# A change to a kernel

A Trainium2 kernel in Tile for eight cores. Each change is traced through the code before it is run; then its result is given, and at the end why.

## The inputs

From the reference program:

~~~python
D_MODEL = 1024
BATCH = 1
SEQ = 256
DEPTH = 1
HG_HEADS = 4
HG_DK = 128
HG_DV = 128
HG_W = HG_HEADS * HG_DV
HG_CHUNK = 64
HG_F_MIN = 1e-6
DA_HEADS = 4
DA_DQK = 64
DA_DV = 2 * DA_DQK
DA_W = DA_HEADS * DA_DV
DA_QBLOCK = 128
MASK_VALUE = -1e30
RW_HEADS = 8
RW_DH = 64
RW_W = RW_HEADS * RW_DH
RW_LORA_W = 64
RW_LORA_A = 64
RW_LORA_G = 128
RW_IN_SIZES = (RW_W, RW_W, RW_W, RW_LORA_W, RW_LORA_A, RW_LORA_G)
RW_IN_W = 1792
RW_GN_EPS = 64e-5
IN_SIZES = (HG_HEADS * HG_DK, HG_HEADS * HG_DK, HG_W, HG_W,
            DA_HEADS * 2 * DA_DQK, DA_HEADS * 2 * DA_DQK, DA_W, RW_IN_W)
IN_W = 5376
N_BRANCH = 3
MIX_W = HG_W + DA_W + RW_W
N_EXPERTS = 16
N_GROUPS = 4
EXPERTS_PER_GROUP = 4
TOP_K = 2
D_EXPERT = 512
ALPHA = (2.0 * DEPTH) ** 0.25
BETA = (8.0 * DEPTH) ** -0.25
LN_EPS = 1e-5
RMS_EPS = 1e-6
kernel_name = "hybrid_hgrn2_diffattn_rwkv7_groupmoe_deepnorm"
_drawn_inputs = setup_float32
def setup_float32(seed: int = 0) -> dict:
    key = jax.random.key(0)
    ks = iter(jax.random.split(key, 40))
    L, D = DEPTH, D_MODEL
    def nrm(shape, std):
        return std * jax.random.normal(next(ks), shape, jnp.float32)
    return {
        "x": nrm((BATCH, SEQ, D), 1.0),
        "c": nrm((BATCH, D), 1.0),
        "w_ada": nrm((L, D, 6 * D), 0.5 * D ** -0.5),
        "b_ada": nrm((L, 6 * D), 0.02),
        "w_in": nrm((L, D, IN_W), D ** -0.5),
        "hg_lb_logits": nrm((L, HG_HEADS * HG_DK), 1.0),
        "hg_norm_g": 1.0 + nrm((L, HG_DV), 0.02),
        "da_lambda": nrm((L, 4, DA_DQK), 0.1),
        "da_subln_g": 1.0 + nrm((L, DA_DV), 0.02),
        "rw_mu": jax.random.uniform(next(ks), (L, RW_IN_W), jnp.float32),
        "rw_w0": -1.0 + nrm((L, RW_W), 0.5),
        "rw_w_up": nrm((L, RW_LORA_W, RW_W), 0.1),
        "rw_a0": nrm((L, RW_W), 0.1),
        "rw_a_up": nrm((L, RW_LORA_A, RW_W), RW_LORA_A ** -0.5),
        "rw_g_up": nrm((L, RW_LORA_G, RW_W), RW_LORA_G ** -0.5),
        "rw_k_k": 0.85 + nrm((L, RW_W), 0.02),
        "rw_k_a": 1.0 + nrm((L, RW_W), 0.02),
        "rw_r_k": nrm((L, RW_HEADS, RW_DH), 0.1),
        "rw_gn_g": 1.0 + nrm((L, RW_W), 0.02),
        "rw_gn_b": nrm((L, RW_W), 0.02),
        "w_merge": nrm((L, N_BRANCH, D, D), D ** -0.5),
        "b_merge": nrm((L, N_BRANCH, D), 0.02),
        "w_branch": nrm((L, MIX_W, D), BETA * HG_W ** -0.5),
        "w_out": nrm((L, D, D), BETA * D ** -0.5),
        "ln_g": 1.0 + nrm((L, 2, D), 0.02),
        "ln_b": nrm((L, 2, D), 0.02),
        "w_router": nrm((D, N_EXPERTS), D ** -0.5),
        "router_bias": nrm((N_EXPERTS,), 0.01),
        "w_exp_gate": nrm((L, N_EXPERTS, D, D_EXPERT), D ** -0.5),
        "w_exp_up": nrm((L, N_EXPERTS, D, D_EXPERT), D ** -0.5),
        "w_exp_down": nrm((L, N_EXPERTS, D_EXPERT, D), BETA * D_EXPERT ** -0.5),
    }
def setup_float32(seed=0):
    import zlib
    import numpy as np
    out = dict(_drawn_inputs(seed))
    spreads = {}
    factors = {'hg_norm_g': 3.818,
     'da_lambda': 2.688,
     'da_subln_g': 3.991,
     'rw_k_k': 8.0,
     'rw_k_a': 3.735,
     'rw_gn_g': 8.0,
     'rw_gn_b': 8.0,
     'b_merge': 4.056}
    for name, (base, spread) in spreads.items():
        noise = np.random.default_rng([zlib.crc32(name.encode()), seed]).standard_normal(out[name].shape)
        drawn = base * np.exp(spread * noise) if base else spread * noise
        out[name] = __import__('jax').numpy.asarray(drawn.astype(out[name].dtype))
    for name, factor in factors.items():
        out[name] = (out[name] * factor).astype(out[name].dtype)
    return out
def setup_inputs():
    return {k: jnp.asarray(v).astype(jnp.bfloat16) for k, v in setup_float32(0).items()}
~~~

## The kernel

This version passes the check below. Parts that the changes do not touch are left out, as marked.

~~~python
import ml_dtypes
import numpy as np
import concourse.bass as bass
from concourse import mybir
BF = mybir.dt.bfloat16
F32 = mybir.dt.float32
F16 = mybir.dt.float16
ALU = mybir.AluOpType
ACTF = mybir.ActivationFunctionType
AX = mybir.AxisListType
GROUP = [list(range(8))]
ALPHA = 2.0 ** 0.25
KAPPA = float(np.exp(-0.5))
LEVELS = (64, 32, 16, 8, 4)
LN_EPS, RMS_EPS, GN_EPS, KK_EPS = 1e-5, 1e-6, 64e-5, 1e-12
NLF_MAX = float(-np.log(1e-6))
ECLIP = 1e15
ND = (6, 2)
FILL_ROUNDS = (1,)
def input_shard_spec():
    a8 = ("core_a", "core_b", "hbm")
    return {
# ... lines 23 to 35 left out
        "w_exp_gate": (None, a8, None, None),
        "w_exp_up": (None, a8, None, None),
        "w_exp_down": (None, a8, None, None),
    }
def _common_table():
    s = np.arange(128)[:, None]
    t = np.arange(128)[None, :]
    parts = [np.eye(128)]
    for hs in LEVELS:
        b = 2 * hs
        parts.append((s // b == t // b) & (t % b >= hs) & (s % b < hs))
    parts.append((s // 4 == t // 4) & (s <= t))
    parts.append(s < t)
    parts.append(s <= t)
    parts.append(s > t)
    rs = np.ones((128, 256))
    rs[:, 128] = 0.0
    parts.append(rs)
    return np.concatenate([np.asarray(p, np.float32) for p in parts], axis=1).astype(ml_dtypes.bfloat16)
def _core_table():
    out = np.zeros((8, 128, 528), np.float32)
    i = np.arange(128)[:, None]
    j = np.arange(128)[None, :]
    for c in range(8):
        h, half = c // 2, c % 2
        slope = 2.0 ** (-8.0 * (h + 1) / 4)
        d = i - j
        out[c, :, 0:128] = np.where(d >= 0, -8 * slope * d, -1e30)
        out[c, :, 128:256] = -8 * slope * (d + 128) if half else -1e30
        out[c, :, 264] = half
        out[c, 2 * c, 272:400] = 1.0
        out[c, 2 * c + 1, 400:528] = 1.0
    return out.astype(ml_dtypes.bfloat16)
def kernel(tc, ins, outs):
    nc = tc.nc
    V, S, G, T, SP = nc.vector, nc.scalar, nc.gpsimd, nc.tensor, nc.sync
    act = S.activation
    common = nc.inline_tensor(_common_table(), name="common_tab")
    percore = nc.inline_tensor(_core_table(), name="core_tab")
    dep = mybir.DependencyInfo(mybir.DependencyClass.Sync, mybir.DependencyReason.DATA)
    def after(i, j):
        tc.add_manual_dep(i.ins, j.ins.name, dep, reason="pace")
    with (
        tc.sbuf_pool(name="sb", bufs=1) as sb,
        tc.tile_pool(name="psum", bufs=4, space=bass.MemoryType.PSUM) as ps,
        nc.allow_low_precision("bf16 activations"),
        nc.allow_non_contiguous_dma("weight slices"),
    ):
        pools = [sb]
        phase1 = tc.sbuf_pool(name="phase1", bufs=1)
        phase2 = tc.sbuf_pool(name="phase2", bufs=1, reuse_waits="tile")
        keep = {}
        def hold(shape, dt, name):
            keep[name] = sb.tile(shape, dt, name=name)
        def st(shape, dt, name, tag=None):
            if name in keep:
                return keep[name]
            return pools[-1].tile(shape, dt, name=name, tag=tag or name)
        hold([128, 1536], BF, "ctab")
        hold([128, 528], BF, "ktab")
        hold([128, 128], F32, "ident_f")
        hold([128, 128], F16, "ident_h")
        for nm in ("pc", "npc", "omp", "mod", "modp"):
            hold([128, 48], F32, nm)
        hold([128, 8, 128], BF, "wb")
        hold([64, 8, 128], BF, "wbr")
        hold([128, 8, 1024], BF, "wo")
        hold([128, 8, 16], BF, "wr")
        hold([128, 8, 16], F32, "wrf")
        hold([128, 16], BF, "rbias")
        hold([128, 8, 512], BF, "wg0")
        hold([128, 8, 512], BF, "wu0")
        def slab(shape, name, tag):
            return sb.tile(shape, BF, name=name, tag=tag)
        hold([128, 128], BF, "ones_bf")
        hold([128, 128], F32, "ones_f")
        hold([128, 512], BF, "fill")
        hold([128, 3, 256], F32, "gate")
        hold([128, 8, 32], F32, "xTo")
        for nm in ("oDA", "oHG"):
            hold([128, 128], F16, nm)
            hold([128, 8, 128], F16, nm + "_r")
        hold([64, 256], F16, "oRW")
        hold([64, 8, 256], F16, "oRW_r")
        hold([128, 8, 32], F16, "mgR")
        hold([128, 8, 4, 32], BF, "uR0")
        hold([128, 8, 4, 32], BF, "uR1")
        hold([16, 8, 32], BF, "cR")
        for a, n in enumerate(ND):
            hold([128, 8, 32 * n], BF, "yR%d" % a)
        hold([32, 1024], BF, "lnb2")
        pools.append(phase1.__enter__())
        def pw(shape, dt, name):
            return ps.tile(shape, dt, name=name, tag="pw", bufs=4)
        def ph(shape, dt, name):
            return ps.tile(shape, dt, name=name, tag="ph", bufs=2)
        def pd(shape, dt, name):
            return ps.tile(shape, dt, name=name, tag="pd", bufs=2)
        def load_table(set_id):
            return S.add_instruction(mybir.InstLoadActFuncSet(act_func_set_id=set_id, name=nc.get_next_instruction_name(), engine=S.engine, ins=[], outs=[]))
        s1 = st([48, 128], BF, "s1")
        s0 = st([8, 128], BF, "s0")
        ctab = st([128, 1536], BF, "ctab")
        xt = st([128, 2, 1024], BF, "xt")
        slab_b = slab([128, 8192], "slab_b", "slabB")
        slab_a = slab([128, 8192], "slab_a", "slabA")
        wada1 = slab_b[:, 0:2048].rearrange("p (k c) -> p k c", k=8)
        wada2 = slab_b[:, 2048:6144].rearrange("p (k c) -> p k c", k=8)
        s2 = st([12, 128], BF, "s2")
        s3 = st([32, 128], BF, "s3")
        wup = st([128, 2, 64], BF, "wup")
        gup = st([128, 64], BF, "gup")
        w_rk = slab_b[:, 6144:7168].rearrange("p (k a q) -> p k a q", k=8, a=2)
        w_v = slab_b[:, 7168:7680].rearrange("p (k c) -> p k c", k=8)
        w_lo = st([128, 8, 256], BF, "w_lo")
        w_f = slab_a[:, 0:1024].rearrange("p (k c) -> p k c", k=8)
        w_q = slab_a[:, 1024:2048].rearrange("p (k c) -> p k c", k=8)
        w_oiv = slab_a[:, 2048:5120].rearrange("p (k c) -> p k c", k=8)
        w_dq = slab_a[:, 5120:6144].rearrange("p (k c) -> p k c", k=8)
        w_dk = slab_a[:, 6144:7168].rearrange("p (k c) -> p k c", k=8)
        ktab = st([128, 528], BF, "ktab")
        V.memset(s2[:], 0.0)
        eps = st([128, 3], F32, "eps")
        for q, e_ in enumerate((GN_EPS, RMS_EPS, RMS_EPS / (1.0 - (0.8 - 0.6)) ** 2)):
            V.memset(eps[:, q:q + 1], e_)
        V.memset(wup[:], 0.0)
        SP.dma_start(out=s0[:], in_=ins["c"][0].rearrange("(k p) -> k p", p=128))
        S.dma_start(out=ctab[:, 0:128], in_=common[:, 0:128])
        S.dma_start(out=xt[:, 1, :], in_=ins["x"][0, 128:256, :])
# ... lines 165 to 175 left out
        wav = ins["w_ada"][0].rearrange("(k p) c -> p k c", p=128)
        SP.dma_start(out=wada1, in_=wav[:, :, bass.ds(off256, 256)])
        SP.dma_start(out=xt[:, 0, :], in_=ins["x"][0, 0:128, :])
        pv = V.partition_id()
        hv = V.snap((pv % 2) * 128)
        win = ins["w_in"]
        def wslice(dst, base, n, off):
            return SP.dma_start(out=dst, in_=win[0, :, bass.ds(off + base, n)].rearrange("(k p) c -> p k c", p=128))
        SP.dma_start(out=s2[3:5, :], in_=ins["rw_mu"][0, 1536:1792].rearrange("(a p) -> a p", p=128))
        SP.dma_start(out=s2[5:6, :].rearrange("o (a q) -> o a q", a=2), in_=ins["rw_mu"][0:1, 0:1024].rearrange("o (a q) -> o a q", a=2)[:, :, bass.ds(off64, 64)])
# ... lines 186 to 188 left out
        SP.dma_start(out=wup[64:128, 1, :], in_=ins["rw_a_up"][0])
        SP.dma_start(out=gup[:], in_=ins["rw_g_up"][0])
        SP.dma_start(out=s3[0:16, :], in_=ins["ln_g"][0].rearrange("a (k p) -> (a k) p", p=128))
        SP.dma_start(out=s3[16:32, :], in_=ins["ln_b"][0].rearrange("a (k p) -> (a k) p", p=128))
        ident = ctab[:, 0:128]
        hgmask = ctab[:, 128:896].rearrange("p (l t) -> p l t", l=6)
        m2 = ctab[:, 896:1152].rearrange("p (a t) -> p a t", a=2)
        ml = ctab[:, 1152:1280]
        rst = ctab[:, 1280:1536]
        ones_bf = st([128, 128], BF, "ones_bf")
        V.memset(ones_bf[:], 1.0)
        fill = st([128, 512], BF, "fill")
        V.memset(fill[:], 1.0)
        def warm(n, gate_inst=None):
            d_ = pw([128, 512], F32, "fill_ps")
            for q in range(n):
                i_ = T.matmul(d_[:], ones_bf[:], fill[:], start=True, stop=True)
                if gate_inst is not None and q == 0:
                    after(i_, gate_inst)
        warm(4)
        ones_f = st([128, 128], F32, "ones_f")
        G.memset(ones_f[:], 1.0)
        ident_f = st([128, 128], F32, "ident_f")
        V.tensor_copy(ident_f[:], ident)
        ident_h = st([128, 128], F16, "ident_h")
        G.tensor_copy(ident_h[:], ident)
        c_ps = pd([128, 8], BF, "c_ps")
        T.transpose(c_ps[:], s0[:], ident[0:8, 0:8])
        warm(3)
        cb_ps = pd([128, 48], BF, "cb_ps")
        T.transpose(cb_ps[:], s1[:], ident[0:48, 0:48])
        cc_ = st([128, 8], F32, "cc_")
        V.tensor_copy(cc_[:], c_ps[:])
        cb = st([128, 48], F32, "cb")
        ce = st([128, 8], F32, "ce")
        act(ce[:], c_ps[:], ACTF.Exp, scale=-1.0)
        V.tensor_scalar(ce[:], ce[:], ECLIP, 1.0, ALU.min, ALU.add)
        V.reciprocal(ce[:], ce[:])
        V.tensor_tensor(ce[:], cc_[:], ce[:], ALU.mult)
        csil = st([128, 8, 2], BF, "csil")
        V.tensor_copy(csil[:, :, 0], ce[:])
        i_ = V.tensor_tensor(csil[:, :, 1], ce[:], csil[:, :, 0], ALU.subtract)
        after(V.tensor_copy(cb[:], cb_ps[:]), i_)
        mod = st([128, 48], F32, "mod")
        modp = st([128, 48], F32, "modp")
        modl_inst = []
        modl_mm = [None]
        pe_gate = []
        def pe_late(i, first):
            if first and pe_gate:
                after(i, pe_gate[-1])
            return i
        def modulation(w, nj, base, name):
            m_ps = (pw if nj > 2 else pd)([128, nj, 2], F32, name + "_ps")
            for j in range(nj):
                for k in range(8):
                    modl_mm[0] = pe_late(T.matmul(m_ps[:, j, :], w[:, k, 128 * j:128 * j + 128], csil[:, k, :], start=k == 0, stop=k == 7), j + k == 0)
            ml_ = st([128, nj], F32, name + "_l")
            modl_inst.append(V.tensor_reduce(ml_[:], m_ps[:], AX.X, ALU.add))
            mr_ = st([128, 8, nj], F32, name + "_r")
            with tc.collective(replica_groups=GROUP, shared_outs=[mr_[:]], sems=1) as cc:
                (rv,) = cc.sems
                inc = cc.remote_dma_broadcast_einops(mr_[:], ml_[:], remote_sem=rv, repeat="R p f -> S p R f")
                cc.wait_inc(rv, inc, acquire=[mr_[:]])
            sl = slice(base, base + 8 * nj)
            V.tensor_tensor(mod[:, sl], mr_[:].rearrange("p r j -> p (r j)"), cb[:, base:base + 8 * nj], ALU.add)
            modl_inst.append(V.tensor_scalar(modp[:, sl], mod[:, sl], 1.0, None, ALU.add))
        xT = st([128, 8, 256], BF, "xT")
        modulation(wada1, 2, 0, "mod1")
        for kk in range(2):
            xp = pd([128, 4, 256], BF, "xp")
            for b in range(4):
                k = 4 * kk + b
                for a in range(2):
                    T.transpose(xp[:, b, 128 * a:128 * a + 128], xt[:, a, 128 * k:128 * k + 128], ident)
            (V.tensor_copy if kk % 2 else S.copy)(xT[:, 4 * kk:4 * kk + 4, :], xp[:])
        gated = [
            SP.dma_start(out=w_rk[:, :, 0, :], in_=win[0, :, bass.ds(off64 + 3584, 64)].rearrange("(k p) c -> p k c", p=128)),
            SP.dma_start(out=w_rk[:, :, 1, :], in_=win[0, :, bass.ds(off64 + 4096, 64)].rearrange("(k p) c -> p k c", p=128)),
            wslice(w_v, 4608, 64, off64),
            SP.dma_start(out=ctab[:, 128:], in_=common[:, 128:]),
            wslice(w_f, 512, 128, off128),
            wslice(w_q, 0, 128, off128),
            wslice(w_oiv[:, :, 0:128], 1536, 128, off128),
            wslice(w_oiv[:, :, 128:256], 1024, 128, off128),
            wslice(w_oiv[:, :, 256:384], 3072, 128, off128),
            SP.dma_start(out=ktab[:], in_=percore[bass.ds(pid, 1)].rearrange("o p c -> (o p) c")),
            wslice(w_dq, 2048, 128, off128),
            wslice(w_dk, 2560, 128, off128),
        ]
        gng = st([128, 64], BF, "gng")
        gnb = st([128, 64], BF, "gnb")
        hng = st([128, 128], BF, "hng")
        dsg = st([128, 128], BF, "dsg")
        dlm = st([128, 256], BF, "dlm")
        gated.append(SP.dma_start(out=wada2, in_=wav[:, :, bass.ds(off512 + 2048, 512)]))
        gated.append(SP.dma_start(out=gng[:], in_=ins["rw_gn_g"][0:1, :].to_broadcast([128, 64])))
        gated.append(SP.dma_start(out=gnb[:], in_=ins["rw_gn_b"][0:1, :].to_broadcast([128, 64])))
        gated.append(SP.dma_start(out=hng[:], in_=ins["hg_norm_g"][0:1, :].to_broadcast([128, 128])))
        gated.append(SP.dma_start(out=dsg[:], in_=ins["da_subln_g"][0:1, :].to_broadcast([128, 128])))
        gated.append(SP.dma_start(out=dlm[:], in_=ins["da_lambda"].rearrange("o a d -> o (a d)").to_broadcast([128, 256])))
        for g_ in gated:
            after(g_, modl_inst[0])
        pc = st([128, 48], F32, "pc")
        npc = st([128, 48], F32, "npc")
        hpc = st([128, 48], F32, "hpc")
        omp = st([128, 48], F32, "omp")
        s2_ps = pd([128, 12], BF, "s2_ps")
        T.transpose(s2_ps[:], s2[:], ident[0:12, 0:12])
        V.tensor_copy(pc[:, 32:44], s2_ps[:])
        V.tensor_scalar(npc[:, 32:44], pc[:, 32:44], -1.0, None, ALU.mult)
        V.tensor_scalar(hpc[:, 32:44], pc[:, 32:44], 0.5, None, ALU.mult)
        V.tensor_scalar(omp[:, 32:44], pc[:, 32:44], -1.0, 1.0, ALU.mult, ALU.add)
        warm(6)
        uh = st([128, 8, 386], F16, "uh")
        G.memset(uh[:, :, 128:130], 0.0)
        for k in range(8):
            dst = uh[:, k, 130:386]
            if k in (1, 4):
                act(dst, xT[:, k, :], ACTF.Identity, scale=modp[:, 8 + k:9 + k], bias=mod[:, k:k + 1])
            else:
                (G if k in (3, 6) else V).tensor_scalar(dst, xT[:, k, :], modp[:, 8 + k:9 + k], mod[:, k:k + 1], ALU.mult, ALU.add)
        own_inst = V.tensor_copy(uh[:, :, 0:128], uh[:, :, bass.ds(hv + 130, 128)])
        wm = st([128, 3, 8, 128], BF, "wm", "wm")
        last_g = SP.dma_start(out=wm[:], in_=ins["w_merge"][0].rearrange("b (k p) c -> p (b k) c", p=128))
        after(last_g, modl_inst[0])
        wb = st([128, 8, 128], BF, "wb")
        wbr = st([64, 8, 128], BF, "wbr")
        after(SP.dma_start(out=wb[:], in_=ins["w_branch"][0, 0:1024, :].rearrange("(k p) c -> p k c", p=128)), modl_inst[0])
        rwb = ins["w_branch"][0, 1024:1536, :].rearrange("(k p) c -> p k c", p=64)
        after(SP.dma_start(out=wbr[:], in_=rwb), modl_inst[0])
        wo = st([128, 8, 1024], BF, "wo")
        after(SP.dma_start(out=wo[:], in_=ins["w_out"][0].rearrange("(k p) c -> p k c", p=128)), modl_inst[0])
        wr = st([128, 8, 16], BF, "wr")
        after(SP.dma_start(out=wr[:], in_=ins["w_router"].rearrange("(k p) e -> p k e", p=128)), modl_inst[0])
        lnb2 = st([32, 1024], BF, "lnb2")
        after(SP.dma_start(out=lnb2[:], in_=ins["ln_b"][0, 1:2, :].to_broadcast([32, 1024])), modl_inst[0])
        rbias = st([128, 16], BF, "rbias")
        after(SP.dma_start(out=rbias[:], in_=ins["router_bias"].rearrange("(o e) -> o e", o=1).to_broadcast([128, 16])), modl_inst[0])
        wg = [st([128, 8, 512], BF, "wg0")[:], None]
        wu = [st([128, 8, 512], BF, "wu0")[:], None]
        def load_w(dst, nm, e, ks=slice(None)):
            return SP.dma_start(out=dst[:, ks], in_=ins[nm][0, e].rearrange("(k p) c -> p k c", p=128)[:, ks])
        xTo = st([128, 8, 32], F32, "xTo")
        after(V.tensor_scalar(xTo[:], xT[:, :, bass.ds(pv * 32, 32)], ALPHA, None, ALU.mult), own_inst)
        def mm8(o_, ws_, cols):
            for k in range(8):
                last = pe_late(T.matmul(o_, ws_[k], uh[:, k, cols], start=k == 0, stop=k == 7), k == 0)
                mm_all.append(last)
            return last
        mm_all = []
        proj_last = []
        def proj2(o_, w):
            for cols, half_ in ((slice(0, 128), 0), (slice(130, 258), 1)):
                mm8(o_[:, 128 * half_:128 * half_ + 128], [w[:, k, :] for k in range(8)], cols)
        def proj(w, m, cols, name, out=None):
            p_ = pw([m, 257], F32, name) if out is None else out
            proj_last.append(mm8(p_[:] if out is None else p_, [w[:, k, :] for k in range(8)], cols))
            return p_
        allc = slice(130, 386)
        shc = slice(129, 386)
        def shift(p_, m, col, name, dst, first=None):
            tmp = st([m, 256], F32, name + "_tmp")
            i_ = act(tmp[:], p_[:, 1:257], ACTF.Copy, scale=omp[0:m, col:col + 1])
            if first is not None:
                after(i_, first)
            for lo, hi, d in dst:
                V.scalar_tensor_tensor(d, p_[lo:hi, 0:256], pc[lo:hi, col:col + 1], tmp[lo:hi, :], ALU.mult, ALU.add)
# ... lines 357 to 435 left out
        act(sgb[:], sgb[:], ACTF.Exp, scale=-1.0)
        ownf = slice(0, 256)
        own = slice(0, 128)
        z_ps = ph([128, 256], F32, "z_ps")
        proj2(z_ps, w_f)
# ... lines 441 to 457 left out
        for c in range(2):
            cs = slice(128 * c, 128 * c + 128)
            gb_ = T.matmul(gb_ps[:, c, 0], bk[:, 0, cs], ar[:, c, 0, :], start=True, stop=True)
            n_inst = T.matmul(n_ps[:, c, :], ar[:, c, 0, :], bk[:, 0, cs], start=True, stop=True)
# ... lines 462 to 516 left out
        for c in range(2):
            cs = slice(128 * c, 128 * c + 128)
            rhs = ar[:, c].rearrange("p a t -> p (a t)")
            gk_ = T.matmul(gk_ps[:, c].rearrange("p a t -> p (a t)"), bk[:, 1, cs], rhs, start=True, stop=True)
# ... lines 521 to 564 left out
        after(S.copy(dqb[0:64, 0, :], dq_ps[0:64, :]), ee_inst)
        i_ = V.tensor_copy(dqb[64:128, 1, :], dq_ps[64:128, :])
        after(i_, ar_inst)
        after(lred_inst, i_)
        dk_ps = pd([128, 256], F32, "dk_ps")
        proj2(dk_ps, w_dk)
# ... lines 571 to 612 left out
        T.matmul(s_ps, vtok[:, 3, :], vtok[:, 0, :], start=True, stop=False)
        i_ = T.matmul(s_ps, vtok[:, 2, :], ws[:, 0, :], start=False, stop=True)
        T.matmul(o_ps[:, 0, :], gkm[:, 0, 1, :], vtok[:, 0, :], start=True, stop=False)
        o0_inst = T.matmul(o_ps[:, 0, :], grb[:, 0, :], ws[:, 0, :], start=False, stop=True)
        after(o0_inst, i_)
        sf = st([64, 1], F32, "sf")
        V.tensor_tensor(sf[:], dd[:, 0, 0, 127:128], cd[:, 191:192], ALU.add)
        act(sf[:], sf[:], ACTF.Exp, scale=-KAPPA)
        s1s = st([64, 64], F32, "s1s")
        V.tensor_scalar(s1s[:], s_ps, sf[:], None, ALU.mult)
        after(T.matmul(x_ps[:, 1, :], gkm[:, 1, 0, :], vtok[:, 1, :], start=True, stop=False), i_)
        x1_inst = T.matmul(x_ps[:, 1, :], ar[:, 1, 0, :], s1s[:], start=False, stop=True)
        after(x1_inst, o0_inst)
# ... lines 626 to 646 left out
        for c in range(2):
            V.scalar_tensor_tensor(orw[:, c, :], on[:, c, :], grs[:, c:c + 1], gof[:, c, :], ALU.mult, ALU.add)
        pe_gate.append(neu)
        gate = st([128, 3, 256], F32, "gate")
        gt = {}
        def merge_mm(b):
            gt[b] = (pd if b == 1 else pw)([128, 256], F32, "gt_ps")
            mm8(gt[b][:], [wm[:, b, k, :] for k in range(8)], allc)
        def merge_act(b, first):
            after(act(gate[:, b, :], gt[b][:], ACTF.Exp, bias=npc[:, 32 + b:33 + b], scale=-1.0), first)
            V.tensor_scalar(gate[:, b, :], gate[:, b, :], ECLIP, 1.0, ALU.min, ALU.add)
            after(act(gate[:, b, :], gate[:, b, :], ACTF.Ln), hss_inst)
            act(gate[:, b, :], gate[:, b, :], ACTF.Exp, scale=-1.0)
        hd = st([128, 6, 128], F32, "hd")
        for l, hs in enumerate(LEVELS):
            nb = 64 // hs
            cv = hc[:, 0:128].rearrange("p (n b) -> p n b", b=2 * hs)
            hv_ = hd[:, l, :].rearrange("p (n b) -> p n b", b=2 * hs)
            mid = cv[:, :, hs - 1:hs].to_broadcast([128, nb, hs])
            G.tensor_tensor(hv_[:, :, 0:hs], mid, cv[:, :, 0:hs], ALU.subtract)
            G.tensor_tensor(hv_[:, :, hs:2 * hs], cv[:, :, hs:2 * hs], mid, ALU.subtract)
        cv = hc[:, 0:128].rearrange("p (n b) -> p n b", b=4)
        G.tensor_tensor(hd[:, 5, :].rearrange("p (n b) -> p n b", b=4), cv, cv[:, :, 1:2].to_broadcast([128, 32, 4]), ALU.subtract)
        he = st([128, 7, 128], F32, "he", "xT")
        for l0 in (0, 2, 4):
            after(act(he[:, l0:l0 + 2, :], hd[:, l0:l0 + 2, :], ACTF.Exp, scale=-1.0), sq_all[5 + l0])
        after(act(he[:, 6, :], hd[:, 5, :], ACTF.Exp), neu)
        qe = st([128, 7, 128], F32, "qe")
        ke = st([128, 7, 128], F32, "ke", "w_lo")
        for l0, l1 in ((0, 3), (3, 5)):
            nl = l1 - l0
            G.tensor_tensor(ke[:, l0:l1, :], he[:, l0:l1, :], hkb[:, 0:128].unsqueeze(1).to_broadcast([128, nl, 128]), ALU.mult)
            nl = 3
            G.tensor_tensor(qe[:, l0:l0 + nl, :], he[:, l0:l0 + nl, :], qb[:].unsqueeze(1).to_broadcast([128, nl, 128]), ALU.mult)
        G.tensor_tensor(ke[:, 5, :], he[:, 6, :], hkb[:, 0:128], ALU.mult)
        hx = st([128, 256], F32, "hx")
        after(act(hx[:, 0:128], hc[:, 0:128], ACTF.Exp, scale=-1.0), neu)
        G.tensor_scalar(hx[:, 128:256], hc[:, 128:256], hc[:, 255:256], None, ALU.subtract)
        after(act(hx[:, 128:256], hx[:, 128:256], ACTF.Exp), neu)
        G.tensor_tensor(qe[:, 6, :], hx[:, 0:128], qb[:], ALU.mult)
        G.tensor_tensor(ke[:, 6, :], hx[:, 128:256], hkb[:, 128:256], ALU.mult)
        G.tensor_tensor(ogs[:], ogr[:], oge[:], ALU.mult)
        G.tensor_tensor(ogs[:], ogs[:], hng[:], ALU.mult)
        after(load_w(wg[0], "w_exp_gate", 0, slice(0, 4)), w1_inst)
        at = st([128, 7, 128], F16, "at")
        a1_ps = ph([128, 4, 128], F32, "a1_ps")
        for l in range(4):
            a1_last = i_ = T.matmul(a1_ps[:, l, :], ke[:, l, :], qe[:, l, :], start=True, stop=True)
            after(i_, pT_inst if l > 1 else w1_inst)
        at_inst = V.tensor_tensor(at[:, 0:4, :], a1_ps[:], hgmask[:, 0:4, :], ALU.mult)
        after(at_inst, ws1_inst)
        a2_ps = ph([128, 3, 128], F32, "a2_ps")
        for l in range(3):
            a2_last = i_ = T.matmul(a2_ps[:, l, :], ke[:, 4 + l, :], qe[:, 4 + l, :], start=True, stop=True)
            after(i_, o1_last)
            after(i_, a1_last)
        for q in range(3):
            after(T.matmul(mtw[1][:], ones_bf[:], fill[:], start=True, stop=True), w1_inst)
        at2_inst = V.tensor_tensor(at[:, 4:6, :], a2_ps[:, 0:2, :], hgmask[:, 4:6, :], ALU.mult)
        act(at[:, 6, :], a2_ps[:, 2, :], ACTF.Copy, scale=flag[:])
        dm_inst = V.tensor_tensor(dss[:], dss[:], rs0[:], ALU.mult)
        after(dm_inst, at2_inst)
        oda_inst = V.scalar_tensor_tensor(oda[:], do_ps[:], dss[:], dsg[:], ALU.mult, ALU.mult)
        pe_gate.append(a2_last)
        modulation(wada2, 4, 16, "mod2")
        pe_gate.append(neu)
        ho_ps = ph([128, 128], F32, "ho_ps")
        for l in range(7):
            ho_last = i_ = T.matmul(ho_ps[:], at[:, l, :], ivb[:, 1 if l == 6 else 0, 0:128], start=l == 0, stop=l == 6)
            if l == 0:
                after(i_, modl_mm[0])
        hsq = st([128, 128], F32, "hsq")
        hss = st([128, 1], F32, "hss")
        act(hsq[:], ho_ps[:], ACTF.Square, accum_out=hss[:])
        act(hss[:], hss[:], ACTF.Ln, bias=eps[:, 1:2], scale=1.0 / 128)
        hss_inst = act(hss[:], hss[:], ACTF.Exp, scale=-0.5)
        ohg = st([128, 128], F32, "ohg")
        V.scalar_tensor_tensor(ohg[:], ho_ps[:], hss[:], ogs[:], ALU.mult, ALU.mult)
        slab_b2 = slab([128, 8192], "slab_b2", "slabB")
        wg[1] = slab_b2[:, 0:4096].rearrange("p (k c) -> p k c", k=8)
        wu[1] = slab_b2[:, 4096:8192].rearrange("p (k c) -> p k c", k=8)
        slab_a2 = slab([128, 8192], "slab_a2", "slabA")
        wd = slab_a2[:].rearrange("p (e m c) -> p e m c", e=2, m=4)
        oS = {nm: st([64, 256] if nm == "oRW" else [128, 128], F16, nm) for nm in ("oDA", "oHG", "oRW")}
        oR = {nm: st([64, 8, 256] if nm == "oRW" else [128, 8, 128], F16, nm + "_r") for nm in ("oDA", "oHG", "oRW")}
        oT_ps = pw([64, 2, 128], F32, "oRW_ps")
        for c in range(2):
            T.transpose(oT_ps[:, c, :], orw[:, c, :], ident_f[:])
        V.tensor_copy(oS["oRW"][:], oT_ps[:].rearrange("p c t -> p (c t)"))
        for nm, src, pool_ in (("oDA", oda, pd), ("oHG", ohg, ph)):
            oT_ps = pool_([128, 128], F32, nm + "_ps")
            T.transpose(oT_ps[:], src[:], ident_f[:])
            V.tensor_copy(oS[nm][:], oT_ps[:])
        pe_gate.append(ho_last)
        merge_mm(2)
        merge_act(2, dss_inst)
        merge_mm(1)
        pe_gate.append(neu)
        merge_act(1, hss_inst)
        merge_mm(0)
        merge_act(0, hss_inst)
        s3_ps = pd([128, 32], BF, "s3_ps")
        T.transpose(s3_ps[:], s3[:], ident[0:32, 0:32])
        after(V.tensor_copy(pc[:, 0:32], s3_ps[:]), ar_inst)
        phase1.__exit__(None, None, None)
        pools[-1] = phase2.__enter__()
        with tc.collective(replica_groups=GROUP, shared_outs=[oR["oDA"][:], oR["oHG"][:], oR["oRW"][:]], sems=3) as cc:
            def send(nm, sem):
                return cc.remote_dma_broadcast_einops(oR[nm][:], oS[nm][:], remote_sem=sem, repeat="R p f -> S p R f")
            inc = send("oDA", cc.sems[0])
            send("oRW", cc.sems[2])
            send("oHG", cc.sems[1])
            cc.wait_inc(cc.sems[0], inc, acquire=[oR["oDA"][:]])
            cc.wait_inc(cc.sems[2], inc, acquire=[oR["oRW"][:]])
            cc.wait_inc(cc.sems[1], inc, acquire=[oR["oHG"][:]])
        br01 = [pd([128, 256], F32, "br0"), ph([128, 256], F32, "br1")]
        br2 = pw([128, 256], F32, "br2")
        def branch(b, nm):
            o4 = oR[nm][:].rearrange("p (h a) t -> p h a t", a=2)
            for h in range(4):
                i_ = T.matmul(br01[b][:], wb[:, 4 * b + h, :], o4[:, h], start=h == 0, stop=h == 3)
            return i_
        br_first = branch(1, "oDA")
        for r in range(8):
            T.matmul(br2[:], wbr[:, r, :], oR["oRW"][:, r, :], start=r == 0, stop=r == 7)
        br_last = branch(0, "oHG")
        warm(8, br_last)
        mg01 = st([128, 2, 256], F32, "mg01")
        mgf = st([128, 256], F32, "mgf")
        V.tensor_tensor(mg01[:, 1, :], br01[1][:], gate[:, 1, :], ALU.mult)
        V.tensor_tensor(mgf[:], br2[:], gate[:, 2, :], ALU.mult)
        V.tensor_tensor(mgf[:], mgf[:], mg01[:, 1, :], ALU.add)
        V.tensor_tensor(mg01[:, 0, :], br01[0][:], gate[:, 0, :], ALU.mult)
        mgs = st([128, 256], F16, "mgs")
        mgs_inst = V.tensor_tensor(mgs[:], mgf[:], mg01[:, 0, :], ALU.add)
        mgR = st([128, 8, 32], F16, "mgR")
        with tc.collective(replica_groups=GROUP, shared_outs=[mgR[:]], sems=1) as cc:
            (rv,) = cc.sems
            inc = cc.remote_dma_broadcast_einops(mgR[:], mgs[:].rearrange("p (s j) -> p s j", j=32), remote_sem=rv, rearrange="R p S f -> S p R f")
            cc.wait_inc(rv, inc, acquire=[mgR[:]])
        mix = [pw([128, 4, 32], F32, "mix%d" % a) for a in range(2)]
        for d in range(8):
            for k in range(8):
                i_ = T.matmul(mix[d // 4][:, d % 4, :], wo[:, k, 128 * d:128 * d + 128], mgR[:, k, :], start=k == 0, stop=k == 7)
                if d + k == 0:
                    mix_first = i_
        warm(3, i_)
        after(load_w(wg[0], "w_exp_gate", 0, slice(4, 8)), mix_first)
        after(load_w(wu[0], "w_exp_up", 0), mix_first)
        def bc(col, n=8):
            return col.unsqueeze(2).to_broadcast([128, n, 32])
        def bt(row, n=8):
            return row.unsqueeze(1).to_broadcast([128, n, 32])
        ab = st([128, 2, 8], F32, "ab")
        after(V.tensor_tensor(ab[:, 0, :], pc[:, 0:8], modp[:, 32:40], ALU.mult), mgs_inst)
        after(V.tensor_tensor(ab[:, 1, :], pc[:, 16:24], modp[:, 32:40], ALU.mult), mgs_inst)
        V.tensor_tensor(ab[:, 1, :], ab[:, 1, :], mod[:, 24:32], ALU.add)
        r1 = st([128, 8, 32], F32, "r1")
        rb1 = st([128, 2, 8, 32], BF, "rb1")
        mx_ = st([128, 8, 32], F32, "mx_")
        sp1 = pw([128, 2, 32], F32, "sp1")
        H = (slice(0, 4), slice(4, 8))
        for a in range(2):
            V.tensor_tensor(mx_[:, H[a]], mix[a][:], bc(modp[:, 16 + 4 * a:20 + 4 * a], 4), ALU.mult)
            V.tensor_tensor(r1[:, H[a]], mx_[:, H[a]], xTo[:, H[a]], ALU.add)
            act(rb1[:, 1, H[a]], r1[:, H[a]], ACTF.Square)
            V.tensor_copy(rb1[:, 0, H[a]], r1[:, H[a]])
            for d in range(4 * a, 4 * a + 4):
                T.matmul(sp1[:], ones_bf[:], rb1[:, :, d, :], start=d == 0, stop=d == 7)
        m1 = st([128, 2, 32], F32, "m1")
        m1_inst = V.tensor_scalar(m1[:], sp1[:], 1.0 / 1024, None, ALU.mult)
        v1 = st([128, 32], F32, "v1")
        V.tensor_tensor(v1[:], m1[:, 0, :], m1[:, 0, :], ALU.mult)
        V.tensor_tensor(v1[:], m1[:, 1, :], v1[:], ALU.subtract)
        v1_inst = V.tensor_scalar(v1[:], v1[:], 0.0, LN_EPS, ALU.max, ALU.add)
        act(v1[:], v1[:], ACTF.Ln)
        act(v1[:], v1[:], ACTF.Exp, scale=-0.5)
        n1 = st([128, 8, 32], F32, "n1")
        G.tensor_tensor(n1[:], r1[:], bt(m1[:, 0, :]), ALU.subtract)
        u2f = st([128, 8, 32], F32, "u2f")
        after(V.tensor_tensor(u2f[:], n1[:], bc(ab[:, 0, :]), ALU.mult), v1_inst)
        u2b = [st([128, 128], BF, "u2b%d" % a) for a in range(2)]
        for a in range(2):
            i_ = V.tensor_tensor(u2f[:, H[a]], u2f[:, H[a]], bt(v1[:], 4), ALU.mult)
            if a:
                after(i_, u2_inst)
            u2_inst = V.tensor_tensor(u2b[a][:].rearrange("p (d j) -> p d j", d=4), u2f[:, H[a]], bc(ab[:, 1, H[a]], 4), ALU.add)
        V.tensor_tensor(u2f[:], u2f[:], bc(ab[:, 1, :]), ALU.add)
        warm(9, m1_inst)
        uR = [st([128, 8, 4, 32], BF, "uR%d" % a) for a in range(2)]
        with tc.collective(replica_groups=GROUP, shared_outs=[uR[0][:], uR[1][:]], sems=2) as cc:
            incs = []
            for a in range(2):
                incs.append(cc.remote_dma_broadcast_einops(uR[a][:].rearrange("p r d j -> p r (d j)"), u2b[a][:], remote_sem=cc.sems[a], repeat="R p f -> S p R f"))
            for a in range(2):
                cc.wait_inc(cc.sems[a], incs[a], acquire=[uR[a][:]])
        wrf = st([128, 8, 16], F32, "wrf")
        after(V.tensor_copy(wrf[:], wr[:]), mgs_inst)
        lg_ps = pw([32, 16], F32, "lg_ps")
        for k in range(8):
            lg_last = T.matmul(lg_ps[:], u2f[:, k, :], wrf[:, k, :], start=k == 0, stop=k == 7)
        warm(3, lg_last)
        after(load_w(wg[1], "w_exp_gate", 1), lg_last)
        lmx = st([32, 1], F32, "lmx")
        V.tensor_reduce(lmx[:], lg_ps[:], AX.X, ALU.max)
        V.tensor_scalar(lmx[:], lmx[:], -1.0, None, ALU.mult)
        pr = st([32, 16], F32, "pr")
        psm = st([32, 1], F32, "psm")
        pexp = act(pr[:], lg_ps[:], ACTF.Exp, bias=lmx[:], accum_out=psm[:])
        silu_table = load_table(18)
        after(silu_table, pexp)
        V.reciprocal(psm[:], psm[:])
        sel = st([32, 16], F32, "sel")
        V.scalar_tensor_tensor(sel[:], pr[:], psm[:], rbias[0:32, :], ALU.mult, ALU.add)
        s44 = sel[:].rearrange("p (g e) -> p g e", e=4)
        pairs = st([32, 4, 6], F32, "pairs")
        V.tensor_tensor(pairs[:, :, 0:3], s44[:, :, 0:3], s44[:, :, 1:4], ALU.add)
        V.tensor_tensor(pairs[:, :, 3:5], s44[:, :, 0:2], s44[:, :, 2:4], ALU.add)
# ... lines 865 to 881 left out
        sgs = {}
        def gate_up(e, m):
            gp = pw([128, 256], F32, "gp")
            up = (ph if m % 2 else pd)([128, 256], F32, "up")
# ... lines 886 to 893 left out
            sgs[e, m] = sg
            return last, silu
        def weigh(e, m):
            G.tensor_tensor(hT[:, e, m, :], sgs[e, m][:], cbr[:, e, :], ALU.mult)
        first, _ = gate_up(0, 0)
# ... lines 899 to 912 left out
        for e in range(2):
            i_ = T.matmul(cb2_ps[:, e, :], ktab[0:16, 272 + 128 * e:400 + 128 * e], cR[:].rearrange("p r j -> p (r j)"), start=True, stop=True)
            after(i_, last3)
        cbr = st([128, 2, 256], F32, "cbr")
        cbr_inst = S.copy(cbr[:], cb2_ps[:])
# ... lines 918 to 922 left out
        for e in range(2):
            for m in range(4):
                if (e, m) not in sgs:
                    _, silu = gate_up(e, m)
                    weigh(e, m)
# ... lines 928 to 937 left out
        after(exp_table, silu)
        base = [sum(ND[:a]) for a in range(len(ND))]
        part = [a for a, n in enumerate(ND) for _ in range(n)]
        ys = [st([128, 8, n, 32], BF, "ys%d" % a) for a, n in enumerate(ND)]
        yR = [st([128, 8, n * 32], BF, "yR%d" % a) for a, n in enumerate(ND)]
        for d in range(8):
# ... lines 944 to 947 left out
            ypv = yp[:].rearrange("p (s j) -> p s j", j=32)
            dst = ys[part[d]][:, :, d - base[part[d]], :]
            sc = modp[:, 40 + d:41 + d]
            if d == 7:
                V.tensor_scalar(dst[:, 0:4], ypv[:, 0:4], sc, None, ALU.mult)
# ... lines 953 to 969 left out
        for a, n in enumerate(ND):
            lo = base[a]
            y_ps.append((pw, ph)[a]([128, n, 32], F32, "y_ps%d" % a))
            yv = y_ps[a][:].rearrange("p d j -> p (d j)")
# ... lines 974 to 995 left out
        for a, n in enumerate(ND):
            lo = base[a]
            V.tensor_tensor(fo[:, lo:lo + n, :], y_ps[a][:], m2_[:].unsqueeze(1).to_broadcast([128, n, 32]), ALU.subtract)
        ft = [st([32, 512], BF, "ft%d" % a) for a in range(2)]
        fR = [st([32, 8, 512], BF, "fR%d" % a) for a in range(2)]
        for a in range(2):
            hs = slice(4 * a, 4 * a + 4)
            V.tensor_tensor(fob[:, hs, :], fo[:, hs, :], pc[:, 8 + 4 * a:12 + 4 * a].unsqueeze(2).to_broadcast([128, 4, 32]), ALU.mult)
            ft_ps = (pw, ph)[a]([32, 4, 128], BF, "ft_ps%d" % a)
# ... lines 1005 to 1018 left out
~~~

## The check

Each version is built for the chip and then run in the instruction-level simulator with its race detector on. The run must end, and the outputs must be finite and agree with the reference within bounds. A version can fail by a data race, a semaphore race, a deadlock, NaN or inf, wrong values, a read of memory that it has not written, or a refusal by the build. The simulator fills memory that was never written with NaN and refuses most reads of bytes that still belong to an earlier tile. Tile gives a tile its slot at its first write; tiles of one tag take their slots in the order in which the code first writes them, while other ready work may be reordered; a deadlock over slots is found when the kernel is built. The race detector takes semaphore waits and drains, with what follows from them, as order. Queue order serves between TensorE's matmuls and transposes, except in the row-tile case below; on another engine it does not order a compute instruction's write after an earlier compute instruction's read, whatever the distance. It also counts as data races, when nothing orders them, two engines on one PSUM bank and 32-partition quadrant, reads included; two matmuls from different row tiles of one tiling mode into one bank and quadrant; and two Pool instructions in which different Q7 cores both read or both write the same 16 partitions, the cores being counted from each operand's start partition. A wait on an engine's compute instruction covers its earlier compute instructions. Most reads of SBUF or PSUM bytes last written under another tensor's name are refused, padding included.

## Change 1, to the kernel above

~~~diff
--- before.py
+++ after.py
@@ -250,11 +250,15 @@
                 (rv,) = cc.sems
                 inc = cc.remote_dma_broadcast_einops(mr_[:], ml_[:], remote_sem=rv, repeat="R p f -> S p R f")
                 cc.wait_inc(rv, inc, acquire=[mr_[:]])
-            sl = slice(base, base + 8 * nj)
-            V.tensor_tensor(mod[:, sl], mr_[:].rearrange("p r j -> p (r j)"), cb[:, base:base + 8 * nj], ALU.add)
-            modl_inst.append(V.tensor_scalar(modp[:, sl], mod[:, sl], 1.0, None, ALU.add))
+            def finish_mod(gate_inst=None):
+                sl = slice(base, base + 8 * nj)
+                i_ = V.tensor_tensor(mod[:, sl], mr_[:].rearrange("p r j -> p (r j)"), cb[:, base:base + 8 * nj], ALU.add)
+                if gate_inst is not None:
+                    after(i_, gate_inst)
+                modl_inst.append(V.tensor_scalar(modp[:, sl], mod[:, sl], 1.0, None, ALU.add))
+            return finish_mod
         xT = st([128, 8, 256], BF, "xT")
-        modulation(wada1, 2, 0, "mod1")
+        modulation(wada1, 2, 0, "mod1")()
         for kk in range(2):
             xp = pd([128, 4, 256], BF, "xp")
             for b in range(4):
@@ -708,7 +712,8 @@
         after(dm_inst, at2_inst)
         oda_inst = V.scalar_tensor_tensor(oda[:], do_ps[:], dss[:], dsg[:], ALU.mult, ALU.mult)
         pe_gate.append(a2_last)
-        modulation(wada2, 4, 16, "mod2")
+        finish_mod2 = modulation(wada2, 4, 16, "mod2")
+        after(modl_inst[2], oda_inst)
         pe_gate.append(neu)
         ho_ps = ph([128, 128], F32, "ho_ps")
         for l in range(7):
@@ -732,7 +737,8 @@
         oT_ps = pw([64, 2, 128], F32, "oRW_ps")
         for c in range(2):
             T.transpose(oT_ps[:, c, :], orw[:, c, :], ident_f[:])
-        V.tensor_copy(oS["oRW"][:], oT_ps[:].rearrange("p c t -> p (c t)"))
+        rwc_inst = V.tensor_copy(oS["oRW"][:], oT_ps[:].rearrange("p c t -> p (c t)"))
+        after(rwc_inst, oda_inst)
         for nm, src, pool_ in (("oDA", oda, pd), ("oHG", ohg, ph)):
             oT_ps = pool_([128, 128], F32, nm + "_ps")
             T.transpose(oT_ps[:], src[:], ident_f[:])
@@ -797,6 +803,7 @@
             return col.unsqueeze(2).to_broadcast([128, n, 32])
         def bt(row, n=8):
             return row.unsqueeze(1).to_broadcast([128, n, 32])
+        finish_mod2(mgs_inst)
         ab = st([128, 2, 8], F32, "ab")
         after(V.tensor_tensor(ab[:, 0, :], pc[:, 0:8], modp[:, 32:40], ALU.mult), mgs_inst)
         after(V.tensor_tensor(ab[:, 1, :], pc[:, 16:24], modp[:, 32:40], ALU.mult), mgs_inst)
~~~

### Trace

1. The diff, hunk by hunk.
   - `modulation` keeps its matmuls, its reduce and its collective. The add into `mod[:, sl]` and the +1 into `modp[:, sl]` move into the closure `finish_mod(gate_inst)`.
   - The mod1 call invokes its closure at once.
   - The mod2 call stores its closure, and `after(modl_inst[2], oda_inst)` is added.
   - The copy into `oS["oRW"]` gets the name `rwc_inst` and an edge behind `oda_inst`.
   - `finish_mod2(mgs_inst)` is placed before `ab`. It reads `mod2_r` and `cb` and writes columns 16:48 of `mod` and `modp`.
   - No tag, shape, PSUM bank or semaphore count changes.

2. Does index 2 name the intended instruction? For mod1, the reduce is `modl_inst[0]`, and the immediately called closure appends the modp write as `[1]`. For mod2, the reduce is `[2]`. The deferred closure appends `[3]`, which no printed line indexes. All load gates use `modl_inst[0]`, unchanged. The index is right.

3. Which values does the closure capture? Each `modulation` call has its own locals. For mod1, nj=2, base=0, slice 0:16. For mod2, nj=4, base=16, slice 16:48. `mr_` is [128,8,4], which rearranges to 32 columns, and `cb[:, 16:48]` also has 32. The inner `i_` is local. Both operations are VectorE fp32 in SBUF with both inputs starting at partition 0, so they are legal and in one quadrant.

4. Is anything in columns 16:48 read before the late write?
   - `uh` reads `modp[:, 8+k]` and `mod[:, k]` for k=0..7, which is columns 0 to 15, written by mod1.
   - `merge_act` reads `npc[:, 32+b]`, another tile.
   - `ab` reads `modp[:, 32:40]` and `mod[:, 24:32]`; the mix loop reads `modp[:, 16:24]`; the expert loop reads `modp[:, 40+d]`, up to 47. All of these are traced after `finish_mod2`.
   - The left-out ranges between the mod2 call and the new finish contain no lines; the omissions resume at 865.
   Tile's tracking then orders every reader behind the write.

5. Can the edge from `oda_inst` to the mod2 reduce close a cycle? `oda_inst` needs `do_ps`, `dss` and `dsg`; `dss` needs `dm_inst`, which follows `at2_inst`, which needs `a2_ps`. The mod2 matmuls wait for `a2_last` through `pe_gate`, and the reduce waits for them. Nothing on oda's side reads `mod2_ps`, `mod2_l` or `mod2_r`. `ho` l=0 waits for `modl_mm[0]`, a matmul and not the reduce. The edges run one way.

6. The slot side of the same edge: `mod2_ps` has nj=4, so it takes tag `pw` with four slots, and it is held until the reduce, now behind oda. Later `pw` tiles are `oRW_ps`, then the gates for branches 2 and 0, then `br2`. None is an input of oda, which was traced before them. The edge `rwc_inst` after `oda_inst` similarly holds `oRW_ps` longer. The oDA transpose already needs oda, and oda needs no `oRW_ps`. Waiting lengthens without turning circular.

7. What of the collective? The `remote_dma_broadcast_einops`, its `rv` and `wait_inc` with `acquire=[mr_[:]]` stay inside `modulation`. `ml_` is reduced before the send. The landing bytes are acquired before the delayed add, so the add reads received data. The following oR collective does not depend on the add. No increment lost its wait.

8. The lifetime of `mr_` and `cb` is the delicate place. `keep` holds `mod`, `modp`, `pc`, `gate` and others, but neither `cb` nor `mod2_r`. Both are tiles of `phase1`. The closure runs after `phase1.__exit__` and `phase2.__enter__`. Could phase2 tiles overwrite them first, or wait for a release that waits for mgs?

9. Phase2 tiles traced before the finish are `mg01` (2048 bytes per partition), `mgf` (1024) and `mgs` (512), together 3584. `mgR`, `oR` and the slabs are in `sb`. If placement follows allocation order from the pool's base, phase1 starts with small tables and `xt` of 4096 bytes before `cc_` and `cb`. `cb` then lies beyond 4096, above the three tiles, and `mod2_r` is later still. In that layout the three tiles cover only old early tiles. With `reuse_waits="tile"` they would wait only for those, and no cycle mgs → finish → release of `cb` → mgs forms. A whole-pool release would form exactly that cycle, but the keyword names the tile form. The printed lines do not show the placement itself.

10. Could later phase2 writers run over `cb` or `mod2_r` too soon? `ab` row 0 reads modp, so it follows finish. Row 1's first write also reads modp. `mx_` multiplies by `modp[:, 16:24]`; `r1`, `rb1`, `m1`, `v1`, `n1`, `u2f` and `u2b` descend from it. Router and expert tiles descend from u2. Each of these writes carries a data dependency from finish's +1, which itself follows the add that reads `cb` and `mod2_r`. The reads finish before those bytes are rewritten, even if tile release did not count the late reader. A phase2 landing buffer such as `fR` is written by peers only after data descending from this core's u2 has been exchanged; its sending lines are partly left out.

11. The `after(i_, mgs_inst)` edge: both are on VectorE. mgs needs the branches and gates, neither of which reads columns 16:48, so there is no loop. The add and the +1 are a same-engine read-after-write. The Trainium skill warns in its VectorE page that queue order does not make this safe, but Tile tracks `mod` and adds the wait, as it does for the reduce-and-use chains elsewhere.

12. Weighing. Indices, operands, collective waits, PSUM slots and readers close. The riskiest new access is the read of `cb` and `mod2_r` after their pool has closed. It is closed on the memory side by the small footprint of `mg01`, `mgf` and `mgs` and by the dependency of `mx_` on `modp`. It stays open to a builder that refuses a tile of a closed pool or puts the release cycle on the whole pool. The forecast is a narrow pass, with a slot deadlock or refusal at build as the main alternatives.

Verdict before the run: it passes the check (chance of passing: 52 in 100).

### Result

The version deadlocked.

~~~text
concourse.bass_interp.DeadlockException: Deadlock detected!
Core 0, ins I-923, BassTilePoolBoundary (release boundary of pool phase1) from kernel.py::757 deadlocked waiting for instruction I-1047, InstTensorTensor from kernel.py::255 to complete in instruction I-923
Core 0, ins I-923, BassTilePoolBoundary (release boundary of pool phase1) from kernel.py::757 deadlocked waiting for instruction I-1597, BassTileRelease from test.py::544 to start in instruction I-923
Core 0, ins I-923, BassTilePoolBoundary (release boundary of pool phase1) from kernel.py::757 deadlocked waiting for instruction I-1761, BassTileRelease from test.py::544 to start in instruction I-923
Core 0, ins I-924, BassTilePoolBoundary (alloc boundary of pool phase2) from kernel.py::758 deadlocked waiting for instruction I-923, BassTilePoolBoundary (release boundary of pool phase1) from kernel.py::757 to start in instruction I-924
Core 0, ins I-965, InstTensorTensor from kernel.py::782 deadlocked waiting for instruction I-924, BassTilePoolBoundary (alloc boundary of pool phase2) from kernel.py::758 to complete in instruction I-965
Core 0, ins I-966, InstTensorTensor from kernel.py::783 deadlocked waiting for instruction I-924, BassTilePoolBoundary (alloc boundary of pool phase2) from kernel.py::758 to complete in instruction I-966
Core 0, ins I-967, InstTensorTensor from kernel.py::784 deadlocked waiting for instruction I-966, InstTensorTensor from kernel.py::783 to complete in instruction I-967
Core 0, ins I-967, InstTensorTensor from kernel.py::784 deadlocked waiting for instruction I-965, InstTensorTensor from kernel.py::782 to complete in instruction I-967
Core 0, ins I-967, InstTensorTensor from kernels/tile_own_a70dbb86a
~~~

## Trying a fix

Step 9 names this cycle but dismisses it. I-923, the release boundary of phase1, waits for I-1047, the add in `finish_mod`, and for releases I-1597 and I-1761, likely those of `cb` and `mod2_r`. I-924, the alloc boundary of phase2, waits for I-923, and the products I-965 and I-966 into `mg01` and `mgf` wait for I-924. I-967 adds them, and `mgs_inst` follows. The call `finish_mod2(mgs_inst)` puts I-1047 behind `mgs_inst`, which closes the circle; the message is cut within I-967. A repair must keep every operand of the deferred add out of phase1. Holding both tiles in `sb` does that and preserves the `mgs_inst` edge; `mod` and `modp` are held already.

~~~diff
--- before.py
+++ after.py
@@ -125,4 +125,6 @@
             hold([128, 8, 32 * n], BF, "yR%d" % a)
         hold([32, 1024], BF, "lnb2")
+        hold([128, 48], F32, "cb")
+        hold([128, 8, 4], F32, "mod2_r")
         pools.append(phase1.__enter__())
         def pw(shape, dt, name):
~~~

`st` returns the held tiles, so the late add uses no phase1 tile and the boundary can pass before `mgs`. The `sb` pool grows by 192 + 128 = 320 bytes per partition while phase1 loses as much; the printed sizes suggest room. The remaining risk is the later wait on the mod2 semaphore: if its slot serves a later collective, an increment may become unordered. A hidden second fault of that kind is possible but less likely than a pass. Chance of passing: 78 in 100.

The patched version passed the check.

The pass confirms that holding `cb` and `mod2_r` together removes the cycle; neither line was tested alone, and the patched version was not run on a chip. The patch cures the fault for the check and keeps the deferral, at 320 bytes of `sb` per partition. "must keep every operand" is too strict: the code suggests that holding `mg01`, `mgf` and `mgs`, at 3584 bytes, also breaks the cycle.

## Why change 1 failed

The rule that decides comes from the message: the release boundary of a whole pool waits for late readers of its tiles, and the tiles of the next pool on its bytes wait for that boundary. Before the change the add was traced before `phase1.__exit__(None, None, None)` and had no edge behind `mgs_inst`, so phase1 could be released without any work on phase2 tiles.

On a chip. The build stops while the instructions are being ordered, so no program exists and nothing reaches a chip.

The trace in hindsight. Step 9 went wrong. Step 8 had found the exact place and asked whether phase2 tiles would "wait for a release that waits for mgs". Step 9 answered that "A whole-pool release would form exactly that cycle, but the keyword names the tile form". That took the meaning of `reuse_waits="tile"` from its spelling, and it also built on an assumed placement of `cb` above 4096 bytes.

The code showed enough for suspicion: `keep` lacks both names, the exit stands before the closure's call, `mg01`, `mgf` and `mgs` come from phase2, and the gate is `mgs_inst`.

Step 11 is false too: it looked only at columns 16:48 and declared "no loop", although `mgs_inst` itself reads and writes phase2 tiles and so waits for phase2's boundary. Step 10's ordering by data assumed that the program could be built. Step 12 repeated the closure by footprint while leaving it open. The sum of 3584 bytes is right but decides nothing. Step 2's "All load gates use `modl_inst[0]`" is too wide, since some expert weight loads are gated on `w1_inst`, `mix_first` or `lg_last`, but this has no part in the failure.

To carry over. When a change moves a read past the exit of its tile's pool, check whether the moved instruction is also gated on work that writes tiles of the next pool on the old pool's bytes, since the old pool's release boundary waits for the read and the tiles of a next pool on its bytes wait for that boundary.
